# Transformer block with split fp32r matmuls and a seven-product FFN

A Trainium2 kernel in Tile, and a series of changes to it. Each change is traced through the code, then its result is given.

In the FFN each fp32 operand is split into a float32r high part and a low remainder, and a product of two blocks is three matmuls into PSUM banks of 512 columns, four tagged `mm` and four tagged `mx`. The FFN runs as groups: "gu" groups compute gate and up columns, "dn" groups the down projection of one part of `PARTS`. A group takes some K pairs plainly and the rest, if any, through seven products, which `product` issues into its four banks during the preceding group, with weight sums built in `R0` to `R3` and input sums from `halves` in `Sh` and `Sl`. `lanes.step()` after each plain pair advances generators such as `halves` and `down_input`, so their instructions are issued between the matmuls. Tile derives the waits from tile accesses and slots, and `tc.keep_in_program_order` pins chosen instructions.

## The inputs

The reference program's inputs, by name, type and shape:

~~~text
x: float32 [1, 256, 2048]
p: float32 [1, 1, 256, 256]
ffn1_norm: float32 [1, 2048]
ffn1_w_gu: float32 [1, 2048, 11264]
ffn1_w_down: float32 [1, 5632, 2048]
mix_norm: float32 [1, 2048]
w_in: float32 [1, 2048, 7184]
dn_conv: float32 [1, 4, 3072]
dn_a_log: float32 [1, 8]
dn_dt_bias: float32 [1, 8]
dn_out_norm: float32 [1, 128]
w_out: float32 [1, 2048, 2048]
ffn2_norm: float32 [1, 2048]
ffn2_w_gu: float32 [1, 2048, 11264]
ffn2_w_down: float32 [1, 5632, 2048]
ple_norm: float32 [1, 2048]
ple_w_gate: float32 [1, 2048, 2048]
ple_w_proj: float32 [1, 256, 2048]
final_norm: float32 [2048]
~~~

## The kernel

This version passes the check below. Parts that the changes do not touch are left out, as marked.

~~~python
from contextlib import ExitStack
import numpy as np
import concourse.bass as bass
import concourse.tile as tile
from concourse import mybir
from concourse._compat import with_exitstack
from concourse.masks import make_identity
F32 = mybir.dt.float32
F32R = mybir.dt.float32r
AF = mybir.ActivationFunctionType
ALU = mybir.AluOpType
AX = mybir.AxisListType
P = 128
T = 256
D = 2048
DFF = 5632
NB = 512
KD = D // P
KF = DFF // P
H = 8
LEAD = 2
PARTS = ((0, 3), (3, 7), (7, 11))
NS = 4
NS_DOWN = tuple(3 if i1 - i0 == 4 else 2 for i0, i1 in PARTS)
W_IN_ORDER = (2, 0, 4, 3, 1, 5, 8, 10, 12, 9, 11, 13, 6, 7)
NS_BEHIND = 2
PLAIN = {"1": 2, "2": 1}
EPS = 1e-6
QSCALE = P ** -0.5
@with_exitstack
def block_kernel(ctx, tc, a, out):
    nc = tc.nc
    PSUM = bass.MemoryType.PSUM
    cp = ctx.enter_context(tc.tile_pool(name="cp", bufs=1))
    wp = ctx.enter_context(tc.tile_pool(name="wp", bufs=1))
    act = ctx.enter_context(tc.tile_pool(name="act", bufs=1))
    sm = ctx.enter_context(tc.tile_pool(name="sm", bufs=1))
    ps = ctx.enter_context(tc.tile_pool(name="ps", bufs=1, space=PSUM))
    def mm_ps(name):
        return ps.tile([P, NB], F32, tag="mm", name=name, bufs=4)
    def mx_ps(name):
        return ps.tile([P, NB], F32, tag="mx", name=name, bufs=4)
    lanes = Lanes(4)
    dr = ctx.enter_context(tc.tile_pool(name="dr", bufs=1, space=bass.MemoryType.DRAM))
    def weight_pair(src, pool=wp, bufs=3, parts=1):
        raw = wp.tile([P, 2, NB], F32, tag="raw", name="raw", bufs=4)
        hi = pool.tile([P, 2, NB], F32R, tag="whi", name="whi", bufs=bufs)
        lo = pool.tile([P, 2, NB], F32R, tag="wlo", name="wlo", bufs=bufs)
        for i in range(parts):
            j = slice(2 * i // parts, 2 * (i + 1) // parts)
            nc.sync.dma_start(out=raw[:, j, :], in_=src[:, j, :])
        for i in range(parts):
            j = slice(2 * i // parts, 2 * (i + 1) // parts)
            nc.scalar.copy(hi[:, j, :], raw[:, j, :])
            nc.vector.tensor_tensor(out=lo[:, j, :], in0=raw[:, j, :], in1=hi[:, j, :], op=ALU.subtract)
        return hi, lo
    order, split, done = [], [], [0, 0]
    def next_weights():
        ahead = max(1, min(LEAD, done[1] // 2))
        while done[0] < len(order):
            kind, src = order[done[0]]
            if kind != "load" and sum(k == kind for k, _ in split) > (ahead if kind == "pair" else 1):
                break
            done[0] += 1
            if kind == "load":
                src()
            elif kind == "sum":
                split.append((kind, next(src.sums)))
            else:
                split.append((kind, weight_pair(src, parts=2 if not done[1] and not split else 1)))
        done[1] += 1
        return split.pop(0)[1]
    def accumulate(outs, xs, nk):
        for g in range(nk // 2):
            whi, wlo = next_weights()
# ... lines 76 to 84 left out
            lanes.step()
    def products(ps_t, t, xs, ws, n):
        for g, (whi, wlo) in enumerate(ws):
            for j in range(2):
                k = 2 * g + j
                xh, xl = xs(k)
                c = slice(t * P, (t + 1) * P)
                nc.tensor.matmul(ps_t, xh[:, c], whi[:, j, n], start=k == 0, stop=False)
                nc.tensor.matmul(ps_t, xh[:, c], wlo[:, j, n], start=False, stop=False)
                nc.tensor.matmul(ps_t, xl[:, c], whi[:, j, n], start=False, stop=k == 2 * len(ws) - 1)
    zero = act.tile([P, NB], F32, tag="junk", name="zero", bufs=1)
# ... lines 96 to 99 left out
    fill = sm.tile([P, 64], F32, tag="fill", name="fill")
    nc.gpsimd.memset(fill, 0.0)
    gains = cp.tile([P, 4, KD], F32, tag="gains", name="gains")
    nc.scalar.dma_start(out=gains, in_=a["gains"])
    h = act.tile([P, 2, D], F32, tag="h", name="h")
    ident = cp.tile([P, P], F32, tag="ident", name="ident")
    make_identity(nc, ident)
    mhalf = cp.tile([P, 2 * H], F32, tag="mhalf", name="mhalf")
    nc.vector.memset(mhalf, -0.5)
    warm = cp.tile([P, 16], F32, tag="warm", name="warm")
    nc.scalar.copy(warm, mhalf)
    def new_nT():
        hi = [act.tile([P, 4, T], F32R, tag="nTh", name="nTh", bufs=4) for _ in range(4)]
        lo = [act.tile([P, 4, T], F32R, tag="nTl", name="nTl", bufs=4) for _ in range(4)]
        return hi, lo
    def picker(hi, lo):
        return lambda k: (hi[k // 4][:, k % 4, :], lo[k // 4][:, k % 4, :])
    def split_scaled(hi, lo, src, gain):
        nc.scalar.activation(hi, src, AF.Copy, scale=gain)
        nc.vector.scalar_tensor_tensor(out=lo, in0=src, scalar=gain, in1=hi.bitcast(F32),
                                       op0=ALU.mult, op1=ALU.subtract)
    def transposed(src, dst=None):
        scr = dr.tile([P, 2, 4, P], F32, tag="scr", name="scr", bufs=2)
        tmp = [act.tile([P, 4, P], F32, tag="nat", name="tb", bufs=4) for _ in range(2)]
# ... lines 124 to 130 left out
        if dst is None:
            dst = [act.tile([P, 4, P], F32, tag="nat", name="tT", bufs=4) for _ in range(2)]
# ... lines 133 to 141 left out
        return dst
    def norm_block_behind(nT, which, j, tmp):
        hi, lo = nT
        yield
        tT = tmp()
        yield from transposed(lambda t: h[:, t, block(j)], tT)
        for kk in range(4):
            split_scaled(*(n[j][:, kk, :].rearrange("p (t q y) -> p (t q) y", t=2, q=4) for n in (hi, lo)),
                         tT[:, :, :, 32 * kk:32 * kk + 32].rearrange("p t q y -> p (t q) y"),
                         gains[:, which, 4 * j + kk:4 * j + kk + 1])
            if kk == 1:
                yield
    def norm_block(nT, which, j, tmp, new=mx_ps):
        if j < 3:
            lanes.add(0, norm_block_behind(nT, which, j, tmp))
# ... lines 157 to 169 left out
    def sumsq(stat, t, c, col):
        n = c.stop - c.start
        junk = act.tile([P, NB], F32, tag="junk", name="junk", bufs=1)
        nc.scalar.activation(junk[:, 0:n], h[:, t, c], AF.Square, accum_out=stat[:, t, col:col + 1])
    def block(j):
        return slice(j * NB, (j + 1) * NB)
    def new_stat():
        st = sm.tile([P, 2, 5], F32, tag="stat", name="stat", bufs=2)
        nc.vector.memset(st, 0.0)
        return st
    def rstd(stat, t=None):
        st, n = (stat, 2) if t is None else (stat[:, t:t + 1, :], 1)
        r = sm.tile([P, n], F32, tag="rstd", name="rstd", bufs=2)
        nc.vector.tensor_reduce(out=r, in_=st, axis=AX.X, op=ALU.add)
        nc.vector.tensor_scalar(out=r, in0=r, scalar1=1.0 / D, scalar2=EPS, op0=ALU.mult, op1=ALU.add)
        r2 = sm.tile([P, n], F32, tag="rstd2", name="rstd2", bufs=2)
        nc.gpsimd.tensor_tensor(out=r2, in0=r, in1=mhalf[:, 0:n], op=ALU.pow)
        return r2
    current, sides = [None], {}
    class Group:
        def __init__(self, kind, part, src, quarters, ns, bank, nb=0):
            self.kind, self.part, self.src, self.ns, self.nb, self.bank = kind, part, src, ns, nb, bank
            self.quarters, self.raw, self.first = quarters, {}, False
            self.last = part == len(PARTS) - 1
            self.banks = self.follower = None
            self.plain = [(b, g) for b in range(2) for g in range(ns, len(src[0]))]
            if kind == "dn" and nb == 0:
                self.plain.sort(key=lambda x: x[1] >= len(src[0]) - 2)
            elif kind == "behind":
                self.plain.sort(key=lambda x: x[1] // 2)
            self.sums = self.all_sums()
        def new_banks(self):
            new = mx_ps if self.bank else mm_ps
            self.banks = [new(x) for x in (("d0", "d1") * 2 if self.kind == "dn" else ("g0", "g1", "u0", "u1"))]
        def load(self, j, b):
            self.raw[j, b] = raw = current[0].tile([P, NS, NB], F32, tag=self.home[j, b], name="R")[:, 0:self.ns]
            self.queue.dma_start(out=raw, in_=self.quarters[b][j])
        def loads(self, last=None):
            free = [last.home[q] for q in ((0, 1), (1, 0), (1, 1), (0, 0))] if last else ["R0", "R1", "R2", "R3"]
            self.queue = nc.gpsimd if last else nc.sync
            use = (0, 0), (0, 1), (1, 1), (1, 0)
            self.home = dict(zip(use, free))
            return [("load", lambda q=q: self.load(*q)) for q in use]
        def all_sums(self):
            fp = current[0]
            def halved(j, b):
                w = self.raw[j, b]
                hi = fp.tile([P, NS, NB], F32R, tag="shi", name="shi", bufs=2)[:, 0:self.ns]
                lo = fp.tile([P, NS, NB], F32R, tag="slo", name="slo", bufs=2)[:, 0:self.ns]
                keep(nc.scalar.copy(hi, w))
                nc.vector.tensor_tensor(out=lo, in0=w, in1=hi, op=ALU.subtract)
                return hi, lo
            def keep(ins):
                return tc.keep_in_program_order(ins) if self.first == "2" else ins
            def add(x, y):
                keep(nc.vector.tensor_tensor(out=self.raw[x], in0=self.raw[x], in1=self.raw[y], op=ALU.add))
            def add_loaded(x, y):
                if self.first:
                    return add(x, y)
                nc.gpsimd.dma_start(out=self.raw[x], in_=self.quarters[y[1]][y[0]], accum_op=ALU.add)
            for i, q in enumerate(((0, 0), (0, 0), (0, 0), (0, 1), (1, 0), (1, 1), (0, 0))):
                ws = halved(*q)
                if i == 0:
                    add((0, 0), (0, 1))
                    add_loaded((0, 1), (1, 1))
                elif i == 1:
                    add((0, 0), (1, 1))
                elif i == 2:
                    add_loaded((0, 0), (1, 0))
                yield ws
        def product(self, i):
            if i == 0:
                self.new_banks()
            c11, c21, c12, c22 = self.banks
            out = (c21, c12, c21, c21, c11, c12, c21)[i]
            whi, wlo = next_weights()
            if i == 0 and self.first == "2":
                for x in (c11, c22):
                    nc.tensor.matmul(x, sides[self.kind](0, 0)[0], whi[:, 0, :], start=True, stop=True,
                                     skip_group_check=True)
            for g in range(self.ns):
                xh, xl = sides[self.kind](i, g)
                st, sp = i < 2 and g == 0, i < 4 and g == self.ns - 1
                nc.tensor.matmul(out, xh, whi[:, g, :], start=st, stop=False, skip_group_check=True)
                nc.tensor.matmul(out, xh, wlo[:, g, :], start=False, stop=False, skip_group_check=True)
                nc.tensor.matmul(out, xl, whi[:, g, :], start=False, stop=sp, skip_group_check=True)
            if i < 2:
                nc.scalar.copy((c11, c22)[i], out)
            elif i < 4:
                part = act.tile([P, NB], F32, tag="nat", name="part", bufs=4)
                nc.scalar.copy(part, c21)
                x = (c12, c22)[i - 2]
                nc.vector.tensor_tensor(out=x, in0=x, in1=part, op=ALU.subtract)
    def plan(n):
        def sources(name, blk):
            q, pairs = a[name + "q"][blk], a[name][blk]
            return [q[:, :, g, :].rearrange("j p n -> p j n") for g in range(q.shape[2])] + \
                [pairs[g] for g in range(pairs.shape[0])], q
        groups = []
        for p, (i0, i1) in enumerate(PARTS):
            for i in range(i0, i1):
                plain = PLAIN[n]
                if i < plain:
                    src = [([a[f"w_gu{n}0"][2 * i + b][g] for g in range(KD // 2)], None) for b in range(2)]
                else:
                    src = [sources("w_gu" + n, 2 * (i - plain) + b) for b in range(2)]
                groups.append(Group("gu", p, [x[0] for x in src], [x[1] for x in src], NS if i >= plain else 0,
                                    len(groups) % 2))
            for nb in (0, 2):
                src = [sources(f"w_down{n}{p}", nb + b) for b in range(2)]
                groups.append(Group("dn", p, [x[0] for x in src], [x[1] for x in src], NS_DOWN[p], len(groups) % 2, nb))
        if n == "2":
            src = [sources("w_behind", b) for b in range(2)]
            groups.append(Group("behind", len(PARTS), [x[0] for x in src], [x[1] for x in src], NS_BEHIND,
                                len(groups) % 2))
        if n == "1":
            groups[0].plain.sort(key=lambda x: x[1])
        made, carried = [], []
        for i, group in enumerate(groups):
            group.follower = follower = groups[i + 1] if i + 1 < len(groups) else None
            after = groups[i + 2] if i + 2 < len(groups) else None
            n_plain = len(group.plain)
            at, loads, carried = [], {0: carried}, []
            if follower is not None and follower.ns:
                first = 8 if not group.ns else 4 if follower.kind == "behind" else \
                    1 if group.kind == follower.kind else 2
                at = [min(first + j, n_plain - 1) for j in range(7)]
                if not group.ns:
                    follower.first = n
                    loads.setdefault(max(at[0] - 5, 0), []).extend(follower.loads())
                if after is not None and after.ns:
                    *three, last = after.loads(follower)
                    for x, one in zip((4, 5, 6), three):
                        loads.setdefault(at[x], []).append(one)
                    carried = [last]
            todo = []
            for j, (b, g) in enumerate(group.plain):
                todo.append(("plain", (b, g)))
                order.append(("pair", group.src[b][g]))
                if group.kind == "behind" and g == KD // 2 - 1:
                    order.append(("pair", a["w_pp"][b]))
                for x in range(7):
                    if at and at[x] == j:
                        todo.append(("seventh", x))
                        order.append(("sum", follower))
                order.extend(loads.get(j, []))
            made.append((group, todo))
        return made
    ffn_plan = {"1": plan("1")}
    order += [("pair", a["w_in"][blk][g]) for blk in W_IN_ORDER for g in range(KD // 2)]
    order += [("pair", a["w_out"][nb][g]) for nb in range(4) for g in range(KD // 2)]
    ffn_plan["2"] = plan("2")
    order += [("pair", a["w_pg"][2][g]) for g in range(KD // 2)] + [("pair", a["w_pp"][2])]
    order.append(("pair", a["w_pp"][3]))
    def halves(kind, his, los, ns, wait=0):
        for _ in range(wait):
            yield
        fp = current[0]
        sh = fp.tile([P, NS, 2, 2, P], F32R, tag="Sh", name="Sh")
        sl = fp.tile([P, NS, 2, 2, P], F32R, tag="Sl", name="Sl")
        def side(i, g):
            if i in (0, 4, 6):
                k, t = 2 * (g % 2) + (i > 0), i // 6
                c = slice(t * P, (t + 1) * P)
                return his[g // 2][:, k, c], los[g // 2][:, k, c]
            j, t = {1: (1, 1), 2: (0, 0), 3: (0, 1), 5: (1, 0)}[i]
            return sh[:, g, j, t, :], sl[:, g, j, t, :]
        sides[kind] = side
        for g0 in range(0, ns, 2):
            n = min(2, ns - g0)
            hi, lo = his[g0 // 2], los[g0 // 2]
            keep = lambda ins: ins
            if g0 and n == 1:
                keep = tc.keep_in_program_order
                yield
            if n == 2:
                x = fp.tile([P, 2 * NB], F32, tag="sil", name="S")
            else:
                x = act.tile([P, NB], F32, tag="nat", name="S", bufs=4)
            keep(nc.vector.tensor_tensor(out=x, in0=hi[:, 0:2 * n].bitcast(F32).rearrange("p k x -> p (k x)"),
                                         in1=lo[:, 0:2 * n].bitcast(F32).rearrange("p k x -> p (k x)"), op=ALU.add))
            xv = x.rearrange("p (g j t y) -> p g j t y", g=n, j=2, t=2)
            a11, a12, a21, a22 = (xv[:, :, j, t, :] for t in range(2) for j in range(2))
            for o, y, z, op in ((a22, a21, a22, ALU.subtract), (a21, a11, a21, ALU.subtract),
                                (a11, a22, a11, ALU.subtract), (a12, a11, a12, ALU.add)):
                nc.vector.tensor_tensor(out=o, in0=y, in1=z, op=op)
            sx = [y[:, g0:g0 + n].rearrange("p g j t y -> p (g j t y)") for y in (sh, sl)]
            nc.scalar.copy(sx[0], x)
            nc.vector.tensor_tensor(out=sx[1], in0=x, in1=sx[0], op=ALU.subtract)
            yield
    def ffn(n, nT, r, scale, next_norm, stat):
        xs = picker(*nT)
        late = callable(r)
        with tc.tile_pool(name="ffn", bufs=1) as fp:
            hTh, hTl = [], []
            def down_input(u, sil, th, tl, last):
                queue, keep = (nc.sync, lambda x: x) if last else (nc.scalar, tc.keep_in_program_order)
                for t in range(2):
                    nc.vector.scalar_tensor_tensor(out=sil[:, t, :], in0=u[t], scalar=r[:, t:t + 1], in1=sil[:, t, :],
                                                   op0=ALU.mult, op1=ALU.mult)
                yield
                tb = fp.tile([P, 4, 2, P], F32, tag="tT", name="tb")
                for t in range(2):
                    nc.vector.transpose(tb[:, :, t].rearrange("p c (j x) -> p c j x", j=4),
                                        sil[:, t, :].rearrange("p (j c x) -> p c j x", j=4, c=4))
                if not last:
                    yield
                scr = dr.tile([P, 4, 2, P], F32, tag="scr2", name="scr2", bufs=2)
                for q in range(4):
                    keep(queue.dma_start(out=scr[:, q].rearrange("(c x) t i -> x c (t i)", c=4),
                                         in_=tb[32 * q:32 * q + 32].rearrange("x c t i -> x c (t i)")))
                for _ in range(2 if last else 4):
                    yield
                tT = fp.tile([P, 4, 2, P], F32, tag="tT", name="tT")
                keep(nc.sync.dma_start(out=tT, in_=scr))
                for _ in range(last or 6):
                    yield
                for t in range(2):
                    hi, lo = (x[:, :, t * P:(t + 1) * P].rearrange("p j (q y) -> p q j y", q=4) for x in (th, tl))
                    tv = tT[:, :, t].rearrange("p q (j y) -> p q j y", j=4)
                    keep(nc.scalar.copy(hi, tv))
                    keep(nc.vector.tensor_tensor(out=lo, in0=tv, in1=hi, op=ALU.subtract))
            def gated(g):
                sil = fp.tile([P, 2, NB], F32, tag="sil", name="sil")
                for t in range(2):
                    nc.scalar.activation(sil[:, t, :], g[t], AF.Silu, scale=r[:, t:t + 1])
                return sil
            nxt = None
            current[0] = fp
            lanes.add(1, halves("gu", *nT, NS, 6 if late else 0))
            for group, todo in ffn_plan[n]:
                if group.kind == "behind":
                    break
                dn = group.kind == "dn"
                i0 = PARTS[group.part][0]
                if dn and group.nb and not group.last:
                    lanes.add(1, halves("gu", *nT, NS))
                elif dn and group.nb and group.follower:
                    lanes.add(1, halves("behind", *nxt, NS_BEHIND, 4))
                elif not dn and group.follower.kind == "dn":
                    lanes.add(1, halves("dn", hTh[i0:], hTl[i0:], NS_DOWN[group.part]))
                if dn and group.last and nxt is None:
                    nxt = new_nT()
                if group.banks is None:
                    group.new_banks()
                for kind, one in todo:
                    if kind == "seventh":
                        group.follower.product(one)
                        continue
                    b, g = one
                    whi, wlo = next_weights()
                    for j in range(2):
                        k = 2 * g + j
                        xh, xl = picker(hTh, hTl)(2 * PARTS[group.part][0] * 2 + k) if dn else xs(k)
                        st, sp = not group.ns and k == 0, k == 2 * len(group.src[b]) - 1
                        for t in range(2):
                            c = slice(t * P, (t + 1) * P)
                            out = group.banks[2 * b + t]
                            nc.tensor.matmul(out, xh[:, c], whi[:, j, :], start=st, stop=False, skip_group_check=True)
                            nc.tensor.matmul(out, xh[:, c], wlo[:, j, :], start=False, stop=False, skip_group_check=True)
                            nc.tensor.matmul(out, xl[:, c], whi[:, j, :], start=False, stop=sp, skip_group_check=True)
                    lanes.step()
                    if g < len(group.src[b]) - 1:
                        continue
                    outs = group.banks[2 * b:2 * b + 2]
                    if dn:
                        nb = group.nb + b
                        for t in range(2):
                            hb = h[:, t, block(nb)]
                            nc.vector.scalar_tensor_tensor(out=hb, in0=outs[t], scalar=scale, in1=hb,
                                                           op0=ALU.mult, op1=ALU.add)
                            if group.last:
                                sumsq(stat, t, block(nb), nb)
                        if group.last:
                            norm_block(nxt, next_norm, nb, lambda: fp.tile([P, 2, 4, P], F32, tag="tT", name="tT"),
                                       mm_ps if group.follower or n == "2" else mx_ps)
                            lanes.advance(0)
                    elif b == 0:
                        if not late:
                            sil = gated(outs)
                    else:
                        if late:
                            r = r()
                            sil = gated(group.banks[0:2])
                            late = False
                        th = fp.tile([P, 4, T], F32R, tag="hTh", name="hTh", bufs=max(i1 - i0 for i0, i1 in PARTS))
                        tl = fp.tile([P, 4, T], F32R, tag="hTl", name="hTl", bufs=max(i1 - i0 for i0, i1 in PARTS))
                        hTh.append(th)
                        hTl.append(tl)
                        i0, i1 = PARTS[group.part]
                        last = (3 if i1 - i0 == 4 else 2) if len(hTh) == i1 else 0
                        gen = down_input(outs, sil, th, tl, last)
                        next(gen)
                        lanes.finish(0)
                        lanes.add(0, gen)
                        if last:
                            lanes.advance(0)
        return nxt
    nT = new_nT()
    def load_x(k0):
        xp = act.tile([P, 2, T], F32, tag="nat", name="xT", bufs=4)
        if k0 == 0:
            nc.sync.dma_start(out=xp[:, 0, :], in_=a["xT"][:, 0, :])
            nc.scalar.dma_start(out=xp[:, 1, :], in_=a["xT"][:, 1, :])
        else:
            nc.sync.dma_start(out=xp, in_=a["xT"][:, k0:k0 + 2, :])
        for k in (k0, k0 + 1):
            split_scaled(nT[0][k // 4][:, k % 4, :], nT[1][k // 4][:, k % 4, :], xp[:, k - k0, :],
                         gains[:, 0, k:k + 1])
    stat = new_stat()
# ... lines 480 to 496 left out
    def r1():
        lanes.drain()
        return r_first[0]
# ... lines 500 to 510 left out
    with tc.tile_pool(name="fin", bufs=1) as fp:
        fg = fp.tile([P, D], F32, tag="fg", name="fg")
        nc.scalar.dma_start(out=fg, in_=a["final_norm"].broadcast_to([P, D]))
        ph = fp.tile([P, 2, T], F32R, tag="ph", name="ph")
        pl = fp.tile([P, 2, T], F32R, tag="pl", name="pl")
        def split_p():
            pT = act.tile([P, 2, T], F32, tag="nat", name="pT", bufs=4)
            nc.sync.dma_start(out=pT, in_=a["pT"])
            for _ in range(3):
                yield
            nc.scalar.copy(ph, pT)
            nc.vector.tensor_tensor(out=pl, in0=pT, in1=ph, op=ALU.subtract)
        lanes.add(2, split_p())
        stat = new_stat()
        hf = fp.tile([P, 2, D], F32, tag="hf", name="hf")
        xs = picker(*nT)
        def gated(e, gt, c, t, col):
            n = c.stop - c.start
            s = act.tile([P, NB], F32, tag="nat", name="sg", bufs=4)[:, 0:n]
            nc.scalar.activation(s, gt, AF.Sigmoid, scale=r[:, t:t + 1])
            nc.vector.tensor_tensor(out=s, in0=e, in1=s, op=ALU.mult)
            nc.vector.tensor_tensor(out=h[:, t, c], in0=h[:, t, c], in1=s, op=ALU.add)
            sumsq(stat, t, c, col)
            nc.vector.tensor_tensor(out=hf[:, t, c], in0=h[:, t, c], in1=fg[:, c], op=ALU.mult)
        def embed(new):
            e = [new("e") for _ in range(2)]
            accumulate(e, lambda k: (ph[:, k, :], pl[:, k, :]), 2)
            return e
# ... lines 539 to 555 left out
        gt = [mm_ps("gt") for _ in range(2)]
        accumulate(gt, xs, KD)
        e = embed(mx_ps)
        for t in range(2):
            gated(e[t], gt[t], block(2), t, 2)
        e = embed(mx_ps)
        ws = [weight_pair(a["w_pg"][3][g], fp, KD // 2) for g in range(KD // 2)]
        for t in range(2):
            n = NB >> t
            for i in range(NB // n):
                gt = mm_ps("gt")[:, 0:n]
                products(gt, t, xs, ws, slice(i * n, (i + 1) * n))
                gated(e[t][:, i * n:(i + 1) * n], gt, slice(3 * NB + i * n, 3 * NB + (i + 1) * n), t, 3 + i)
            rt = rstd(stat, t)
            for j in range(4):
# ... lines 571 to 573 left out
                else:
                    nc.vector.tensor_scalar(out=hf[:, t, c], in0=hf[:, t, c], scalar1=rt, scalar2=None, op0=ALU.mult)
                queue = nc.sync if j % 2 else nc.scalar
                queue.dma_start(out=out[t * P:(t + 1) * P, c], in_=hf[:, t, c])
class Lanes:
    def __init__(self, n):
        self.q = [[] for _ in range(n)]
    def add(self, lane, gen):
        self.q[lane].append(gen)
    def advance(self, lane):
        if self.q[lane]:
            try:
                next(self.q[lane][0])
            except StopIteration:
                self.q[lane].pop(0)
    def step(self):
        for lane in range(len(self.q)):
            self.advance(lane)
    def finish(self, lane):
        while self.q[lane]:
            self.advance(lane)
    def drain(self):
        while any(self.q):
            self.step()
def mixer(tc, nc, a, act, mm_ps, mx_ps, accumulate, picker, new_nT, norm_block, sumsq, block, lanes, transposed,
          nT, r, h, stat, ident, mhalf):
    xs = picker(*nT)
    C64 = P // 2
    CONV, CHAIN, STICK, SYSTEM = 0, 1, 2, 3
    blocks = list(W_IN_ORDER)
    with tc.tile_pool(name="mix", bufs=1) as mp, \
            tc.tile_pool(name="dram", bufs=1, space=bass.MemoryType.DRAM) as dp:
        one = mp.tile([P, 1], F32, tag="one", name="one")
        nc.gpsimd.memset(one, 1.0)
        tri = mp.tile([P, P], F32, tag="tri", name="tri")
# ... lines 609 to 612 left out
        conv = mp.tile([P, 3 * H, 4], F32, tag="conv", name="conv")
        nc.scalar.dma_start(out=conv, in_=a["conv"])
        onorm = mp.tile([P, P], F32, tag="onorm", name="onorm")
        nc.scalar.dma_start(out=onorm, in_=a["dn_out_norm"].broadcast_to([P, P]))
        alog = mp.tile([P, H], F32, tag="alog", name="alog")
        nc.scalar.dma_start(out=alog, in_=a["a_log"].broadcast_to([P, H]))
        dtb = mp.tile([P, H], F32, tag="dtb", name="dtb")
        nc.scalar.dma_start(out=dtb, in_=a["dt_bias"].broadcast_to([P, H]))
        Z = mp.tile([P, H, P], F32, tag="Z", name="Z")
        nc.gpsimd.memset(Z, 0.0)
        X = mp.tile([P, H, C64], F32, tag="X", name="X")
        nc.gpsimd.memset(X, 0.0)
        def natural(blk):
            assert blk == blocks.pop(0)
            o = [mm_ps("pj") for _ in range(2)]
            accumulate(o, xs, KD)
            return o
        def to_sbuf(o, dst=None):
            res = []
            for t in range(2):
                s = dst[t] if dst else act.tile([P, NB], F32, tag="nat", name="nat", bufs=4)
                nc.scalar.activation(s, o[t], AF.Copy, scale=r[:, t:t + 1])
                res.append(s)
            return res
        def transpose_pair(nat, pr):
            tr = mx_ps("tr_p")
            for q in range(2):
                for t in range(2):
                    nc.tensor.transpose(tr[:, q * T + t * P:q * T + (t + 1) * P],
                                        nat[t][:, (2 * pr + q) * P:(2 * pr + q + 1) * P], ident)
            return tr
        def transpose4(name, src):
            tr = mx_ps(name)
            for c in range(4):
                nc.tensor.transpose(tr[:, c * P:(c + 1) * P], src(c), ident)
            return tr
        def bc(x):
            return x.rearrange("p (c o) -> p c o", o=1).broadcast_to([P, 4, P])
        def v3(x):
            return x.rearrange("p (c e) -> p c e", c=4)
        def s2(name):
            return mp.tile([P, NB], F32, tag="s2", name=name, bufs=4)
        def w4(name, dt=F32):
            return mp.tile([P, 4 * T], dt, tag="w4", name=name, bufs=6)
        def small(name):
            return mp.tile([P, 2, H], F32, tag=name, name=name)
        xa, beta, nbeta, g, tmp = small("xa"), small("beta"), small("nbeta"), small("g"), small("tmp")
        sB, eG, eT = small("sB"), small("eG"), small("eT")
        cs = mp.tile([P, 3, 2, H], F32, tag="cs", name="cs")
        gc, g1, g2 = cs[:, 0], cs[:, 1], cs[:, 2]
        decayed = []
        def decay_and_beta():
            wab = mp.tile([P, KD, 16], F32, tag="sol", name="wabr")
# ... lines 666 to 668 left out
            wpads = [mp.tile([P, 4, P], F32R, tag="s2", name="wpad", bufs=4) for _ in range(2)]
# ... lines 670 to 692 left out
            ab = mp.tile([P, 2, 16], F32, tag="ab", name="ab")
# ... lines 694 to 703 left out
            ea = mp.tile([P, H], F32, tag="ea", name="ea")
# ... lines 705 to 730 left out
        fill = mp.tile([P, 88], F32, tag="fill", name="fill")
        nc.gpsimd.memset(fill, 0.0)
        knq = [[mp.tile([P, 4, 2, P], F32, tag="kq", name="knq", bufs=4) for _ in range(2)] for _ in range(2)]
        kdec = [mp.tile([P, NB], F32, tag="kd", name="kdec", bufs=2) for _ in range(2)]
        vn_ = [w4("v").rearrange("p (t x) -> p t x", t=2) for _ in range(2)]
        rq = [mp.tile([P, 8], F32, tag="rq", name="rq", bufs=2) for _ in range(2)]
        ready = [0, 0]
        def rnorm(tr, ss, t):
            for c in range(4):
                junk = act.tile([P, NB], F32, tag="junk", name="junk", bufs=1)
                nc.scalar.activation(junk[:, 0:P], tr[:, c * P:(c + 1) * P], AF.Square,
                                     accum_out=ss[:, t * 4 + c:t * 4 + c + 1])
        def inv_sqrt(ss, dst):
            nc.vector.tensor_scalar(out=dst, in0=ss, scalar1=EPS, scalar2=None, op0=ALU.add)
            nc.gpsimd.tensor_tensor(out=dst, in0=dst, in1=mhalf[:, 0:8], op=ALU.pow)
        def conv_silu(nat, part, hg):
            y = mp.tile([P, 4 * T + P], F32, tag="cT", name="cT", bufs=4)[:, 0:4 * T]
# ... lines 748 to 774 left out
            else:
                ss = mp.tile([P, 8], F32, tag="ss", name="ss", bufs=2)
# ... lines 777 to 796 left out
        def dn_block(part, hg):
            nat = to_sbuf(natural(2 * part + hg))
            lanes.add(CONV, conv_silu(nat, part, hg))
        o_nat = [mp.tile([P, 2, NB], F32, tag="onat", name="onat", bufs=2) for _ in range(2)]
        systems, solved, chain_done = {}, [False, False], [False, False]
        def system(hg):
# ... lines 803 to 820 left out
            AT = w4("AT").rearrange("p (t c i) -> p t c i", t=2, c=4)
# ... lines 822 to 835 left out
            N = dec.rearrange("p t c i -> p (t c) i")
            sc = dp.tile([H, 4, 32, 32], F32, tag="sc", name="sc", bufs=2)
# ... lines 838 to 842 left out
            L = mp.tile([P, 4 * T], F32, tag="lt", name="L")
            nc.sync.dma_start(out=L, in_=sc.rearrange("x b j i -> (x b) (j i)")
                              .rearrange("q (o n) -> q o n", o=1).broadcast_to([32, 4, 1024]))
            sol = mp.tile([P, 8, 32], F32, tag="sol", name="sol")
# ... lines 847 to 850 left out
        def chain(hg):
# ... lines 852 to 858 left out
            for i in range(1, 32):
                pm = mp.tile([P, 8, 32], F32, tag="pm", name="pm")
# ... lines 861 to 865 left out
            sc2 = dp.tile([H, 4, 32, 32], F32, tag="sc2", name="sc2", bufs=2)
# ... lines 867 to 907 left out
            def each(pst, lhs, rhs):
                for c in range(4):
                    cc = slice(c * P, (c + 1) * P)
                    nc.tensor.matmul(pst[:, cc], lhs(c), rhs[:, cc], start=True, stop=True)
# ... lines 912 to 918 left out
            S = s2("S")
# ... lines 920 to 926 left out
            R = s2("R")
# ... lines 928 to 941 left out
            coef = mp.tile([P, 8], F32, tag="coef", name="coef", bufs=2)
# ... lines 943 to 961 left out
        def sb_transposed(nat, dst, part, hg):
            if part == 0:
                parts = yield from transposed(lambda t: nat[t])
                qv = dst.rearrange("p (c t q y) -> p t q c y", c=4, t=2, q=4)
                for t in range(2):
                    nc.scalar.copy(qv[:, t], parts[t].rearrange("p q (c y) -> p q c y", c=4))
            else:
                yield from transposed(lambda t: nat[t], dst.rearrange("p (t q x) -> p t q x", t=2, q=4))
            sb_ready[hg] += 1
        def sb_block(part, hg):
            full = mp.tile([P, 4 * T], F32, tag="sb", name="sb", bufs=6)
            o = natural(8 + 2 * part + hg)
            (sq, sk, sv)[part].append(full)
            if part < 2:
                lanes.add(CONV, sb_transposed(to_sbuf(o), full, part, hg))
            else:
                to_sbuf(o, [full[:, t * NB:(t + 1) * NB] for t in range(2)])
                sb_ready[hg] += 1
        sbT = ([], [])
        def stick_a(hd):
# ... lines 982 to 987 left out
            st = mp.tile([P, 3, P + T], F32, tag="cT", name="st", bufs=4)
# ... lines 989 to 1001 left out
            return st
        def stick_b(st):
            at = mx_ps("at")
            for b in range(3):
                nc.tensor.transpose(at[:, b * P:(b + 1) * P], st[:, 0, b * P:(b + 1) * P], ident)
            nc.scalar.copy(st[:, 1], at[:, 0:P + T])
        def stick_c(hd, st):
            hg, c = hd // 4, hd % 4
            aT = st[:, 1]
            o = mx_ps("so")
            nc.tensor.matmul(o[:, 0:T], sv[hg][:, c * P:(c + 1) * P], aT[:, 0:T], start=True, stop=False)
            nc.tensor.matmul(o[:, P:T], sv[hg][:, NB + c * P:NB + (c + 1) * P], aT[:, T:T + P], start=False, stop=True)
            hi, lo = sbT[0][hg][:, c, :], sbT[1][hg][:, c, :]
            nc.scalar.copy(hi, o[:, 0:T])
            nc.vector.tensor_tensor(out=lo, in0=o[:, 0:T], in1=hi, op=ALU.subtract)
        def stick():
            while not chain_done[0] or 1 not in systems:
                yield
            for part in range(2):
                sbT[part].append(mp.tile([P, 4, T], F32R, tag="kq", name="sbT", bufs=4))
# ... lines 1022 to 1035 left out
        def gate(y, hg):
# ... lines 1037 to 1040 left out
            yT = mp.tile([P, 4 * T + P], F32, tag="cT", name="yT", bufs=4)[:, 0:4 * T] \
                .rearrange("p (t q x) -> p t q x", t=2, q=4)
            yield from transposed(lambda t: y[t], yT)
            if hg == 0:
                th, tl = (mp.tile([P, 4 * T], F32R, tag="sb", name="dnT", bufs=6)
                          .rearrange("p (c x) -> p c x", c=4) for _ in range(2))
            else:
                th, tl = (mp.tile([P, 4, T], F32R, tag="kq", name="dnT", bufs=4) for _ in range(2))
# ... lines 1049 to 1065 left out
        for hg in range(2):
            zp = natural(6 + hg)
            y = [act.tile([P, NB], F32, tag="nat", name="zg", bufs=4) for _ in range(2)]
# ... lines 1069 to 1072 left out
        def pick(k):
            oT, hg = ((dnT, 0), (sbT, 0), (sbT, 1), (dnT, 1))[k // 4]
            while len(oT[0]) <= hg or oT is sbT and lanes.q[STICK]:
                lanes.step()
            return oT[0][hg][:, k % 4, :], oT[1][hg][:, k % 4, :]
        for nb in range(4):
# ... lines 1079 to 1084 left out
            norm_block(nxt, 2, nb, lambda: mp.tile([P, 4 * T + P], F32, tag="cT", name="tT", bufs=4)[:, 0:4 * T]
                       .rearrange("p (t q x) -> p t q x", t=2, q=4))
    return nxt
def _blocks(w, cols=NB):
    k, n = w.shape
    return np.ascontiguousarray(w.reshape(k // 256, 2, P, n // cols, cols).transpose(3, 0, 2, 1, 4))
def _parted(m, name, b, ns):
    m[name + "q"] = np.ascontiguousarray(b[:, :ns].transpose(0, 3, 2, 1, 4))
    m[name] = np.ascontiguousarray(b[:, ns:])
# ... lines 1094 to 1126 left out
def kernel(**inputs):
    import concourse.bacc as _bacc
    from concourse.bass_utils import run_bass_kernel_spmd as _run
    nc = _bacc.Bacc("TRN2", target_bir_lowering=False, num_devices=1, dynamic_dma_scratch_size=4096)
    arrays, aps = {}, {}
    for name, v in _layout(inputs).items():
        arrays[f"in_{name}"] = v
        aps[name] = nc.dram_tensor(f"in_{name}", v.shape, mybir.dt.from_np(v.dtype), kind="ExternalInput").ap()
    out = nc.dram_tensor("out_dram", (T, D), F32, kind="ExternalOutput").ap()
    with tile.TileContext(nc) as tc:
        block_kernel(tc, aps, out)
    r = _run(nc, [arrays], core_ids=[0])
    return r.results[0]["out_dram"].reshape(1, T, D)
~~~

## The check

Each version is built for the chip and then run in the instruction-level simulator with its race detector on. The run must end, and the outputs must be finite and agree with the reference within bounds. A version can fail by a data race (a PSUM bank conflict among them), a semaphore race, a deadlock, NaN or inf, wrong values, a read of memory that it has not written, or a refusal by the build. The simulator fills memory that was never written with NaN and refuses most reads of bytes that still belong to an earlier tile. Tile gives a tile its slot at its first write; tiles of one tag take their slots in the order in which the code first writes them, while other ready work may be reordered; a deadlock over slots is found when the kernel is built.

## Change 1, to the kernel above

~~~diff
--- before.py
+++ after.py
@@ -356,7 +356,8 @@
             sx = [y[:, g0:g0 + n].rearrange("p g j t y -> p (g j t y)") for y in (sh, sl)]
             nc.scalar.copy(sx[0], x)
             nc.vector.tensor_tensor(out=sx[1], in0=x, in1=sx[0], op=ALU.subtract)
-            yield
+            if not g0 % 2 + n == 1 or g0 + n == ns:
+                yield
     def ffn(n, nT, r, scale, next_norm, stat):
         xs = picker(*nT)
         late = callable(r)
@@ -406,7 +407,7 @@
                     lanes.add(1, halves("gu", *nT, NS))
                 elif dn and group.nb and group.follower:
                     lanes.add(1, halves("behind", *nxt, NS_BEHIND, 4))
-                elif not dn and group.follower.kind == "dn":
+                elif not dn and group.follower.kind == "dn" and not group.part:
                     lanes.add(1, halves("dn", hTh[i0:], hTl[i0:], NS_DOWN[group.part]))
                 if dn and group.last and nxt is None:
                     nxt = new_nT()
@@ -414,7 +415,11 @@
                     group.new_banks()
                 for kind, one in todo:
                     if kind == "seventh":
-                        group.follower.product(one)
+                        follower = group.follower
+                        follower.product(one)
+                        if group.part and not dn and one == 5 and follower.kind == "gu" and follower.follower.kind == "dn":
+                            p = PARTS[group.part][0]
+                            lanes.add(1, halves("dn", Later(hTh, p), Later(hTl, p), NS_DOWN[group.part]))
                         continue
                     b, g = one
                     whi, wlo = next_weights()
@@ -575,6 +580,11 @@
                     nc.vector.tensor_scalar(out=hf[:, t, c], in0=hf[:, t, c], scalar1=rt, scalar2=None, op0=ALU.mult)
                 queue = nc.sync if j % 2 else nc.scalar
                 queue.dma_start(out=out[t * P:(t + 1) * P, c], in_=hf[:, t, c])
+class Later:
+    def __init__(self, blocks, first):
+        self.blocks, self.first = blocks, first
+    def __getitem__(self, i):
+        return self.blocks[self.first + i]
 class Lanes:
     def __init__(self, n):
         self.q = [[] for _ in range(n)]
~~~

In later parts the "dn" `halves` generator is queued after product 5 of the part's last "gu" group, one group earlier than before, and reaches `hTh` and `hTl` through `Later`. Two things are to be checked: whether each block that `Later` returns is written before `halves` reads it, and whether `S` can take the "sil" slot without a cycle through `sil`, `tb`, `tT` and the kept instructions.

Part 1 starts at block 3 with `NS_DOWN` 3. `Later` is queued in block 5's group after product 5, at pair 6. The step at pair 7 reads `hTh[3]`, whose `down_input` was run out by `lanes.finish(0)` when block 4 closed. The last piece reads `hTh[4]` two steps on, after block 5's `lanes.finish(0)`. Each block's writes are issued before its reads.

The step at pair 7 takes `S` from tag `sil`, which has one slot. Block 5's `sil` has held it since `gated` at pair 3 and frees it after `nc.vector.transpose` into `tb`, issued in the next group. That `tb` needs the one `tT` slot, held by block 4's `tT` until `keep(nc.scalar.copy(hi, tv))` has read it. This copy is issued by `lanes.finish(0)` right after the step, and the scalar instruction just before it is `nc.scalar.copy(sx[0], x)`, whose `x` is `S`.

`keep` holds the copy behind that instruction. So `S` waits for `sil`, `sil` for `tb`, `tb` for `tT`, `tT` for the kept copy, and the kept copy for `S`. The circle is closed and the build deadlocks.

Verdict: it deadlocks.

Result: the version deadlocked.

~~~text
DeadlockException: Deadlock detected!
Tile stat_9615 (needed by I-9616, InstMemset from kernel.py::178) is waiting for a slot of tag 'stat' (without tag= or offset=, a tile's tag is its name) of pool 'sm' (bufs=2); all of that tag's slots are held by stat_116, stat_5416.
Tile S_2679 (needed by I-2680, InstTensorTensor from kernel.py::349) is waiting for a slot of tag 'sil' of pool 'ffn' (bufs=1); all of that tag's slots are held by sil_2526.
Tile R_2949 (needed by I-2950, InstDMACopy from kernel.py::206) is waiting for a slot of tag 'R1' of pool 'ffn' (bufs=1); all of that tag's slots are held by R_2548.
Tile R_2876 (needed by I-2877, InstDMACopy from kernel.py::206) is waiting for a slot of tag 'R3' of pool 'ffn' (bufs=1); all of that tag's slots are held by R_2587.
[cut]
~~~

## Change 2, to the kernel above

~~~diff
--- before.py
+++ after.py
@@ -241,25 +241,24 @@
             if i == 0:
                 self.new_banks()
             c11, c21, c12, c22 = self.banks
-            out = (c21, c12, c21, c21, c11, c12, c21)[i]
+            out = (c11, c12, c21, c22, c11, c12, c21)[i]
             whi, wlo = next_weights()
-            if i == 0 and self.first == "2":
-                for x in (c11, c22):
-                    nc.tensor.matmul(x, sides[self.kind](0, 0)[0], whi[:, 0, :], start=True, stop=True,
-                                     skip_group_check=True)
             for g in range(self.ns):
                 xh, xl = sides[self.kind](i, g)
-                st, sp = i < 2 and g == 0, i < 4 and g == self.ns - 1
+                st, sp = i < 4 and g == 0, i < 4 and g == self.ns - 1
                 nc.tensor.matmul(out, xh, whi[:, g, :], start=st, stop=False, skip_group_check=True)
                 nc.tensor.matmul(out, xh, wlo[:, g, :], start=False, stop=False, skip_group_check=True)
                 nc.tensor.matmul(out, xl, whi[:, g, :], start=False, stop=sp, skip_group_check=True)
-            if i < 2:
-                nc.scalar.copy((c11, c22)[i], out)
-            elif i < 4:
+            def add(out, x, op):
                 part = act.tile([P, NB], F32, tag="nat", name="part", bufs=4)
-                nc.scalar.copy(part, c21)
-                x = (c12, c22)[i - 2]
-                nc.vector.tensor_tensor(out=x, in0=x, in1=part, op=ALU.subtract)
+                nc.scalar.copy(part, x)
+                nc.vector.tensor_tensor(out=out, in0=out, in1=part, op=op)
+            if i == 2:
+                add(c21, c11, ALU.add)
+                add(c12, c21, ALU.subtract)
+            elif i == 3:
+                add(c21, c22, ALU.subtract)
+                add(c22, c12, ALU.add)
     def plan(n):
         def sources(name, blk):
             q, pairs = a[name + "q"][blk], a[name][blk]
@@ -350,7 +349,7 @@
                                          in1=lo[:, 0:2 * n].bitcast(F32).rearrange("p k x -> p (k x)"), op=ALU.add))
             xv = x.rearrange("p (g j t y) -> p g j t y", g=n, j=2, t=2)
             a11, a12, a21, a22 = (xv[:, :, j, t, :] for t in range(2) for j in range(2))
-            for o, y, z, op in ((a22, a21, a22, ALU.subtract), (a21, a11, a21, ALU.subtract),
+            for o, y, z, op in ((a22, a21, a22, ALU.subtract), (a21, a21, a11, ALU.subtract),
                                 (a11, a22, a11, ALU.subtract), (a12, a11, a12, ALU.add)):
                 nc.vector.tensor_tensor(out=o, in0=y, in1=z, op=op)
             sx = [y[:, g0:g0 + n].rearrange("p g j t y -> p (g j t y)") for y in (sh, sl)]
~~~

Products 0 to 3 each start their own bank, four `add` calls combine the banks, the priming matmuls go, and the `a21` difference changes sign in `halves`. Two things are to be checked: whether the `add` calls with the new sign leave the same four sums in `self.banks`, and whether later matmuls with `start=False` find written-bits set where `nc.vector` rewrote `c21`, `c12` and `c22`.

Call the earlier products P0 to P6. The earlier code left P0+P2+P3 in `c21`, P1-P0-P2 in `c12`, P1-(P0+P2+P3) in `c22` and P0 in `c11` before product 4. Now P0 to P3 land in `c11`, `c12`, `c21` and `c22`. After product 2, `c21` becomes P2+P0 and `c12` becomes P1-P0-P2.

Product 3 reads `(0, 1)`, the `a21` place, which now holds `a21` minus `a11`; the next two lines use only `a22`, `a11` and `a12`. Its result is therefore -P3. `add(c21, c22, ALU.subtract)` gives P0+P2+P3, and `add(c22, c12, ALU.add)` gives -P3+P1-P0-P2, the same sum. Products 4 to 6 come after these reads.

Each bank is one 2 KiB tile, and its first matmul has `start=True` over 128 partitions and 512 columns. That sets every written-bit there and clears none in another bank. By the Trainium skill's PSUM page, VectorE writes neither set nor clear the bits, so later `start=False` matmuls add onto the rewritten data. `c11` and `c22` need no priming.

Verdict: it passes the check.

Result: the version passed the check.

## Change 3, on top of change 2

~~~diff
--- before.py
+++ after.py
@@ -21,7 +21,7 @@
 LEAD = 2
 PARTS = ((0, 3), (3, 7), (7, 11))
 NS = 4
-NS_DOWN = tuple(3 if i1 - i0 == 4 else 2 for i0, i1 in PARTS)
+NS_DOWN = (2, 4, 3)
 W_IN_ORDER = (2, 0, 4, 3, 1, 5, 8, 10, 12, 9, 11, 13, 6, 7)
 NS_BEHIND = 2
 PLAIN = {"1": 2, "2": 1}
@@ -276,7 +276,8 @@
                                     len(groups) % 2))
             for nb in (0, 2):
                 src = [sources(f"w_down{n}{p}", nb + b) for b in range(2)]
-                groups.append(Group("dn", p, [x[0] for x in src], [x[1] for x in src], NS_DOWN[p], len(groups) % 2, nb))
+                groups.append(Group("dn", p, [x[0] for x in src], [x[1] for x in src], NS_DOWN[p],
+                                    len(groups) % 2, nb))
         if n == "2":
             src = [sources("w_behind", b) for b in range(2)]
             groups.append(Group("behind", len(PARTS), [x[0] for x in src], [x[1] for x in src], NS_BEHIND,
@@ -320,20 +321,28 @@
     ffn_plan["2"] = plan("2")
     order += [("pair", a["w_pg"][2][g]) for g in range(KD // 2)] + [("pair", a["w_pp"][2])]
     order.append(("pair", a["w_pp"][3]))
-    def halves(kind, his, los, ns, wait=0):
-        for _ in range(wait):
-            yield
-        fp = current[0]
-        sh = fp.tile([P, NS, 2, 2, P], F32R, tag="Sh", name="Sh")
-        sl = fp.tile([P, NS, 2, 2, P], F32R, tag="Sl", name="Sl")
+    def new_sides(kind, his, los):
+        sh, sl = [current[0].tile([P, 4, NS, P], F32R, tag=x, name=x) for x in ("Sh", "Sl")]
         def side(i, g):
             if i in (0, 4, 6):
                 k, t = 2 * (g % 2) + (i > 0), i // 6
                 c = slice(t * P, (t + 1) * P)
                 return his[g // 2][:, k, c], los[g // 2][:, k, c]
-            j, t = {1: (1, 1), 2: (0, 0), 3: (0, 1), 5: (1, 0)}[i]
-            return sh[:, g, j, t, :], sl[:, g, j, t, :]
+            jt = {1: 3, 2: 0, 3: 1, 5: 2}[i]
+            return sh[:, jt, g, :], sl[:, jt, g, :]
         sides[kind] = side
+        return sh, sl
+    def kept_sides(his, los, copy):
+        yield
+        both = new_sides("gu", his, los)
+        for jt in (3, 0, 1, 2):
+            for i in range(2):
+                nc.sync.dma_start(out=both[i][:, jt].bitcast(F32), in_=copy[:, i, jt])
+    def halves(kind, his, los, ns, wait=0, copy=None):
+        for _ in range(wait):
+            yield
+        fp = current[0]
+        both = new_sides(kind, his, los)
         for g0 in range(0, ns, 2):
             n = min(2, ns - g0)
             hi, lo = his[g0 // 2], los[g0 // 2]
@@ -352,10 +361,16 @@
             for o, y, z, op in ((a22, a21, a22, ALU.subtract), (a21, a21, a11, ALU.subtract),
                                 (a11, a22, a11, ALU.subtract), (a12, a11, a12, ALU.add)):
                 nc.vector.tensor_tensor(out=o, in0=y, in1=z, op=op)
-            sx = [y[:, g0:g0 + n].rearrange("p g j t y -> p (g j t y)") for y in (sh, sl)]
-            nc.scalar.copy(sx[0], x)
-            nc.vector.tensor_tensor(out=sx[1], in0=x, in1=sx[0], op=ALU.subtract)
-            yield
+            xs = x.rearrange("p (g c y) -> p c g y", g=n, c=4)
+            sx = [y[:, :, g0:g0 + n, :] for y in both]
+            nc.scalar.copy(sx[0], xs)
+            nc.vector.tensor_tensor(out=sx[1], in0=xs, in1=sx[0], op=ALU.subtract)
+            yield
+        if copy is not None:
+            for _ in range(4):
+                yield
+            for i in range(2):
+                nc.sync.dma_start(out=copy[:, i], in_=both[i].bitcast(F32))
     def ffn(n, nT, r, scale, next_norm, stat):
         xs = picker(*nT)
         late = callable(r)
@@ -374,14 +389,14 @@
                 if not last:
                     yield
                 scr = dr.tile([P, 4, 2, P], F32, tag="scr2", name="scr2", bufs=2)
-                for q in range(4):
-                    keep(queue.dma_start(out=scr[:, q].rearrange("(c x) t i -> x c (t i)", c=4),
-                                         in_=tb[32 * q:32 * q + 32].rearrange("x c t i -> x c (t i)")))
-                for _ in range(2 if last else 4):
+                keep(queue.dma_start(out=scr, in_=tb))
+                for _ in range(2):
                     yield
                 tT = fp.tile([P, 4, 2, P], F32, tag="tT", name="tT")
-                keep(nc.sync.dma_start(out=tT, in_=scr))
-                for _ in range(last or 6):
+                for c in range(4):
+                    keep(queue.dma_start(out=tT[32 * c:32 * c + 32].rearrange("x q t i -> x q (t i)"),
+                                         in_=scr[:, c].rearrange("(q x) t i -> x q (t i)", q=4)))
+                for _ in range(last or 8):
                     yield
                 for t in range(2):
                     hi, lo = (x[:, :, t * P:(t + 1) * P].rearrange("p j (q y) -> p q j y", q=4) for x in (th, tl))
@@ -395,7 +410,8 @@
                 return sil
             nxt = None
             current[0] = fp
-            lanes.add(1, halves("gu", *nT, NS, 6 if late else 0))
+            copy = dr.tile([P, 2, 4, NS, P], F32, tag="sides", name="sides", bufs=2)
+            lanes.add(1, halves("gu", *nT, NS, 6 if late else 0, copy))
             for group, todo in ffn_plan[n]:
                 if group.kind == "behind":
                     break
@@ -456,7 +472,7 @@
                         hTh.append(th)
                         hTl.append(tl)
                         i0, i1 = PARTS[group.part]
-                        last = (3 if i1 - i0 == 4 else 2) if len(hTh) == i1 else 0
+                        last = (4 - NS_DOWN[group.part] + 2 if i1 - i0 == 4 else 2) if len(hTh) == i1 else 0
                         gen = down_input(outs, sil, th, tl, last)
                         next(gen)
                         lanes.finish(0)
~~~

`NS_DOWN` becomes (2, 4, 3), `Sh` and `Sl` are laid out by quadrant and copied to DRAM, and `down_input` does its block exchange on the load. Two things are to be checked: whether `side` returns the blocks that `halves` writes under the new layout, and whether `down_input` with the new `last` fills a part's final `hTh` and `hTl` before the "dn" pairs that read them.

In `x` the columns run (g j t y), so `"p (g c y) -> p c g y"` with `c=4` makes c equal 2j+t. `halves` writes that into `y[:, :, g0:g0 + n, :]`. The former pairs (1,1), (0,0), (0,1) and (1,0) become 3, 0, 1 and 2, exactly the map in `side`. With `NS_DOWN` 4 in part 1 both pieces have n of 2, take `sil` in turn and are issued at pairs 0 and 1 of the last "gu" group, before `gated` takes `sil` at pair 3; product 0 follows pair 2. The DRAM `copy` is written after both "gu" pieces and never read.

The exchange still ends in `tT[32c+x, q] = tb[32q+x, c]`. For a part's last block, `lanes.advance(0)` issues the store, the step at pair 0 yields, and pair 1 issues the loads. With `last` 2 the copies to `th` and `tl` come in the step of pair 3; with 3, in that of pair 4.

The sort puts the last two g after the others. In parts 0 and 1 two g per side precede them, so the last block is first read at pair 4. In part 2, with `NS_DOWN` 3 and `last` 3, it is read at pair 6. Every copy is issued first.

Verdict: it passes the check.

Result: the version passed the check.

## Change 4, to the kernel above

~~~diff
--- before.py
+++ after.py
@@ -241,15 +241,11 @@
             if i == 0:
                 self.new_banks()
             c11, c21, c12, c22 = self.banks
-            out = (c21, c12, c21, c21, c11, c12, c21)[i]
+            out = (c11, c12, c21, c22, c11, c12, c21)[i]
             whi, wlo = next_weights()
-            if i == 0 and self.first == "2":
-                for x in (c11, c22):
-                    nc.tensor.matmul(x, sides[self.kind](0, 0)[0], whi[:, 0, :], start=True, stop=True,
-                                     skip_group_check=True)
             for g in range(self.ns):
                 xh, xl = sides[self.kind](i, g)
-                st, sp = i < 2 and g == 0, i < 4 and g == self.ns - 1
+                st, sp = i < 4 and g == 0, i < 4 and g == self.ns - 1
                 nc.tensor.matmul(out, xh, whi[:, g, :], start=st, stop=False, skip_group_check=True)
                 nc.tensor.matmul(out, xh, wlo[:, g, :], start=False, stop=False, skip_group_check=True)
                 nc.tensor.matmul(out, xl, whi[:, g, :], start=False, stop=sp, skip_group_check=True)
@@ -321,7 +317,7 @@
     ffn_plan["2"] = plan("2")
     order += [("pair", a["w_pg"][2][g]) for g in range(KD // 2)] + [("pair", a["w_pp"][2])]
     order.append(("pair", a["w_pp"][3]))
-    def halves(kind, his, los, ns, wait=0):
+    def halves(kind, his, los, ns, wait=0, at_once=2):
         for _ in range(wait):
             yield
         fp = current[0]
@@ -335,11 +331,12 @@
             j, t = {1: (1, 1), 2: (0, 0), 3: (0, 1), 5: (1, 0)}[i]
             return sh[:, g, j, t, :], sl[:, g, j, t, :]
         sides[kind] = side
-        for g0 in range(0, ns, 2):
-            n = min(2, ns - g0)
-            hi, lo = his[g0 // 2], los[g0 // 2]
+        for g0 in range(0, ns, at_once):
+            n = min(at_once, ns - g0)
+            k0 = 2 * (g0 % 2)
+            hi, lo = (x[g0 // 2][:, k0:k0 + 2 * n] for x in (his, los))
             keep = lambda ins: ins
-            if g0 and n == 1:
+            if g0 == 2 and n == 1:
                 keep = tc.keep_in_program_order
                 yield
             if n == 2:
@@ -350,7 +347,7 @@
                                          in1=lo[:, 0:2 * n].bitcast(F32).rearrange("p k x -> p (k x)"), op=ALU.add))
             xv = x.rearrange("p (g j t y) -> p g j t y", g=n, j=2, t=2)
             a11, a12, a21, a22 = (xv[:, :, j, t, :] for t in range(2) for j in range(2))
-            for o, y, z, op in ((a22, a21, a22, ALU.subtract), (a21, a11, a21, ALU.subtract),
+            for o, y, z, op in ((a22, a21, a22, ALU.subtract), (a21, a21, a11, ALU.subtract),
                                 (a11, a22, a11, ALU.subtract), (a12, a11, a12, ALU.add)):
                 nc.vector.tensor_tensor(out=o, in0=y, in1=z, op=op)
             sx = [y[:, g0:g0 + n].rearrange("p g j t y -> p (g j t y)") for y in (sh, sl)]
@@ -414,7 +411,11 @@
                     group.new_banks()
                 for kind, one in todo:
                     if kind == "seventh":
-                        group.follower.product(one)
+                        follower = group.follower
+                        follower.product(one)
+                        if group.part and not dn and one == 5 and follower.kind == "gu" and follower.follower.kind == "dn":
+                            p = PARTS[group.part][0]
+                            lanes.add(1, halves("dn", Later(hTh, p), Later(hTl, p), NS_DOWN[group.part], 0, 1))
                         continue
                     b, g = one
                     whi, wlo = next_weights()
@@ -575,6 +576,11 @@
                     nc.vector.tensor_scalar(out=hf[:, t, c], in0=hf[:, t, c], scalar1=rt, scalar2=None, op0=ALU.mult)
                 queue = nc.sync if j % 2 else nc.scalar
                 queue.dma_start(out=out[t * P:(t + 1) * P, c], in_=hf[:, t, c])
+class Later:
+    def __init__(self, blocks, first):
+        self.blocks, self.first = blocks, first
+    def __getitem__(self, i):
+        return self.blocks[self.first + i]
 class Lanes:
     def __init__(self, n):
         self.q = [[] for _ in range(n)]
~~~

Products 0 to 3 each start their own bank, the `a21` difference changes sign, and a call queueing the "dn" `halves` through `Later` in single pieces is added. Two things are to be checked: whether the `Sh` and `Sl` behind `sides["dn"]` are fully written at every product that reads them, and whether the copies and subtractions after products 0 to 3 leave the right sums in `self.banks`.

In parts 1 and 2 the line `elif not dn and group.follower.kind == "dn":` still queues its `halves`, so lane 1 gets two for `sides["dn"]`. The first, with a yield per piece, writes g 0 at pair 7 of the earlier group and g 1 at pair 0 of the last "gu" group, yields at pair 1, writes g 2 at pair 2 and ends at pair 3. Products 0 and 1, after pairs 2 and 3, find it whole.

At pair 4 the second starts: `side` now points to a new `Sh`, with g 0 and 1 written and g 2 due at pair 6. Product 2 follows pair 4 and reads `sh[:, 2, 0, 0, :]`, unwritten in this tile, so the read is refused. The tag has one slot, so a chip would find the first tile's equal piece there; this read alone would do no harm.

The sums are wrong too: `c21` holds product 2 without product 0, and product 3's `start` overwrites the copy in `c22`. That begins in earlier groups but stops nothing before the final comparison, so the read is met first.

Verdict: it reads memory that it has not written, or goes out of bounds.

Result: the version read memory that it had not written, or went out of bounds.

~~~text
RuntimeError: Attempt to read data for sbuf tensor Sh_2868 (id: 500) accessed memory that's potentially conflicting with
  - Sh_2677 (line 324, id: 468)
~~~
